# A change to a kernel

A Trainium2 kernel in Tile. Each change is traced through the code before it is run; then its result is given, and at the end why.

## The inputs

From the reference program:

~~~python
D_MODEL = 1024
BATCH = 1
SEQ = 512
DEPTH = 1
CHUNK = 64
Q_BLOCK = 128
PLE_DIM = 256
D_MIX = D_MODEL
D_ATTN = D_MIX // 2
D_CONV = D_MIX - D_ATTN
N_HEADS_A = 4
HEAD_DIM_V = D_ATTN // N_HEADS_A
HEAD_DIM_QK = HEAD_DIM_V // 2
CONV_WIDTH = 3
N_IN_PARTS = 8
D_IN = 4 * D_ATTN + 4 * D_CONV
EPS = 1e-6
SUBLN_EPS = 1e-5
DEPTH_2 = 2
N_MIXERS = 2
FOURIER_GROUPS = 4
FOURIER_GROUP_DIM = D_MODEL // FOURIER_GROUPS
RET_HEADS = 4
RET_QK_DIM = D_MODEL // RET_HEADS
RET_V_DIM = 2 * RET_QK_DIM
RET_CHUNK = 128
ROPE_BASE = 10000.0
D_FF = -(-8 * D_MODEL // (3 * 256)) * 256
_drawn_inputs = setup_inputs
def setup_inputs(seed=0):
    out = dict(first_inputs(seed))
    for name, value in second_inputs(seed + 1).items():
        if name != "x":
            out[name + "_2"] = value
    return out
def setup_inputs(seed=0):
    import zlib
    import numpy as np
    out = dict(_drawn_inputs(seed))
    spreads = {}
    factors = {'lambda_k1': 4.164,
     'lambda_q2': 4.39,
     'subln_gain': 6.354,
     'post_norm_gain': 4.275,
     'ple_norm_gain': 7.597,
     'b_ada_2': 5.312,
     'norm_mix_g_2': 44.333,
     'norm_ffn_g_2': 8.0,
     'final_norm_g_2': 8.049,
     'b_ada_final_2': 4.289}
    for name, (base, spread) in spreads.items():
        noise = np.random.default_rng([zlib.crc32(name.encode()), seed]).standard_normal(out[name].shape)
        drawn = base * np.exp(spread * noise) if base else spread * noise
        out[name] = __import__('jax').numpy.asarray(drawn.astype(out[name].dtype))
    for name, factor in factors.items():
        out[name] = (out[name] * factor).astype(out[name].dtype)
    return out
~~~

## The kernel

This version passes the check below. Parts that the changes do not touch are left out, as marked.

~~~python
import math
import numpy as np
import concourse.bacc as bacc
import concourse.bass as bass
import concourse.tile as tile
from concourse import mybir
from concourse.bass_utils import run_bass_kernel_spmd
F32 = mybir.dt.float32
R = mybir.dt.float32r
BF = mybir.dt.bfloat16
AF = mybir.ActivationFunctionType
ALU = mybir.AluOpType
AXX = mybir.AxisListType.X
D = 1024
T = 512
KD = 8
FT = 22
NEG = -3.0e38
VEC_SIZES = [
    ("pre", 8), ("post", 8), ("pleg", 8), ("subln", 1), ("conv", 12), ("bada", 112),
    ("nmix", 16), ("nffn", 16), ("nfin", 8), ("mask", 1), ("nmask", 1),
]
VEC = {}
# ... lines 24 to 27 left out
NVEC = _o
N_ADA = 112
N_CHUNK = 2 + 32 + 8 + 8 + 3 + 8 + 44 + 22 + 48 + 16 + 44 + 22
FOUR_FIRST = 2 + 32 + 8 + 8 + 3
FOUR = range(FOUR_FIRST, FOUR_FIRST + 8)
class Prog:
    def __init__(self, nc, tc, io, pools):
        self.nc, self.tc, self.io = nc, tc, io
        self.sb, self.tp, self.sp, self.cp, self.pp = pools
        self.n = 0
        self.plan = []
        self.pos = 0
        self.raw = {}
        self.wt = {}
        self.n_dma = 0
        self.n_prep = 0
        self.ahead = 4
        self.cur = -1
        self.hold = False
        self.raw_ahead = 3
        self.ada_dma = 0
        self.ada_done = 0
        self.ada_raw = {}
        self.ada_credit = 0.0
        self.ada_rate = 0.0
        self.ada_limit = N_ADA
    def name(self, s):
        self.n += 1
        return f"{s}{self.n}"
    def big(self, shape=(128, 2, 512), dt=F32, name="b"):
        return self.sb.tile(list(shape), dt, tag="b", name=self.name(name))
    def tmp(self, shape=(128, 512), dt=F32, name="t"):
        return self.tp.tile(list(shape), dt, tag="t", name=self.name(name))
    def small(self, w, name="s"):
        return self.sp.tile([128, w], F32, tag="s", name=self.name(name))
    def const(self, shape, name, dt=F32):
        return self.cp.tile(list(shape), dt, tag=name, name=name)
    def bank(self, name="ps"):
        return self.pp.tile([128, 512], F32, tag="ps", name=self.name(name))
    def dma_to(self, upto):
        nc = self.nc
        while self.n_dma < min(upto, N_CHUNK):
            t = self.big((128, 1024), F32, "raw")
            nc.sync.dma_start(t, self.io["ws"][self.n_dma])
            self.raw[self.n_dma] = t
            self.n_dma += 1
    def prep(self):
        nc = self.nc
        c = self.n_prep
        self.dma_to(c + 1)
        raw = self.raw.pop(c)
        if c in FOUR:
            comb = self.big((128, 4, 2, 128), F32, "comb")
            rv = raw.rearrange("p (g a c) -> p g a c", g=4, a=2)
            nc.vector.scalar_tensor_tensor(
                comb[:, :, 0, :], rv[:, :, 1, :], self.vec("mask", 0), rv[:, :, 0, :], ALU.mult, ALU.add)
            nc.vector.scalar_tensor_tensor(
                comb[:, :, 1, :], rv[:, :, 0, :], self.vec("nmask", 0), rv[:, :, 1, :], ALU.mult, ALU.add)
            raw = comb.rearrange("p g a c -> p (g a c)")
        H = self.big((128, 1024), R, "wh")
        L = self.big((128, 1024), R, "wl")
        nc.scalar.copy(H, raw)
        nc.vector.tensor_tensor(L, raw, H.bitcast(F32), op=ALU.subtract)
        self.wt[c] = (H, L)
        self.n_prep += 1
        self.dma_to(c + 1 + self.raw_ahead)
    def touch(self, c):
        self.cur = c
        while self.n_prep <= c:
            self.prep()
        self.wt.pop(c - 6, None)
        if not self.hold:
            self.tick()
    def tick(self):
        if self.n_prep < min(self.cur + 1 + self.ahead, N_CHUNK):
            self.prep()
        self.ada_credit += self.ada_rate
        while self.ada_credit >= 1.0:
            self.ada_credit -= 1.0
            self.ada_step()
    def block(self, key, width=1):
        c, b = divmod(self.pos, 8)
        assert b + width <= 8
        if b == 0:
            self.touch(c)
        for i in range(width):
            self.plan.append(key + (i,) if width > 1 else key)
        self.pos += width
        H, L = self.wt[c]
        s = slice(b * 128, (b + width) * 128)
        return H[:, s], L[:, s]
    def pad_chunk(self):
        while self.pos % 8:
            self.plan.append(None)
            self.pos += 1
    def ada_load(self, upto):
        while self.ada_dma < min(upto, N_ADA):
            t = self.big((128, 1024), F32, "ada")
            self.nc.sync.dma_start(t, self.io["wada"][self.ada_dma])
            self.ada_raw[self.ada_dma] = t
            self.ada_dma += 1
    def ada_step(self):
        n = self.ada_done
        if n >= self.ada_limit:
            return
        self.ada_load(n + 1)
        junk = self.tmp((128, 1024), BF, "junk")
        self.nc.vector.tensor_tensor_reduce(
            out=junk, in0=self.ada_raw.pop(n), in1=self.cact, scale=1.0, scalar=0.0,
            op0=ALU.mult, op1=ALU.add, accum_out=self.mod[:, n:n + 1])
        self.ada_done += 1
        self.ada_load(min(n + 3, self.ada_limit))
    def ada_need(self, upto):
        while self.ada_done < upto:
            self.ada_step()
    def mod_bias(self, a, b):
        self.ada_need(b)
        self.nc.vector.tensor_tensor(self.mod[:, a:b], self.mod[:, a:b], self.vecs[:, VEC["bada"] + a:VEC["bada"] + b], op=ALU.add)
    def mod_gain(self, name, sc, gain):
        g = self.const((128, 8), name)
        self.nc.vector.scalar_tensor_tensor(g, self.mod[:, sc:sc + 8], 1.0, gain, ALU.add, ALU.mult)
        return g
    def vec(self, name, i):
        o = VEC[name] + i
        return self.vecs[:, o:o + 1]
    def mm3(self, ps, w, r, first, last):
        te = self.nc.tensor
        te.matmul(ps, w[0], r[0], start=first, stop=False)
        te.matmul(ps, w[0], r[1], start=False, stop=False)
        te.matmul(ps, w[1], r[0], start=False, stop=last)
    def split(self, H, L, src, scale=None):
        nc = self.nc
        if scale is None:
            nc.scalar.copy(H, src)
            nc.vector.tensor_tensor(L, src, H.bitcast(F32), op=ALU.subtract)
        else:
            nc.scalar.mul(H, src, scale)
            nc.vector.scalar_tensor_tensor(L, src, scale, H.bitcast(F32), ALU.mult, ALU.subtract)
    def hl(self, t, sl=slice(None)):
        return t[:, 0, sl], t[:, 1, sl]
    def rstd(self, out, parts, dim, eps):
# ... lines 169 to 171 left out
        ps = self.bank("st")
# ... lines 173 to 178 left out
        nc.scalar.activation(out, pv, AF.Sqrt, bias=eps, scale=1.0 / dim)
        nc.vector.reciprocal(out, out)
    def gemm_group(self, name, ms, ks, rhs, nk=None):
        ps = {m: self.bank() for m in ms}
        nk = len(ks)
        for i, k in enumerate(ks):
            for m in ms:
                w = self.block((name, k, m))
                self.mm3(ps[m], w, rhs(k), i == 0, i == nk - 1)
        return ps
    def gemm_tile(self, name, m, ks, rhs):
        ps = self.bank()
        nk = len(ks)
        for i, k in enumerate(ks):
            w = self.block((name, k, m))
            self.mm3(ps, w, rhs(k), i == 0, i == nk - 1)
        return ps
class Norm:
    def __init__(self, p, x, gain, shift, eps, view=None):
        self.p, self.x, self.gain, self.shift, self.eps = p, x, gain, shift, eps
        self.view = view or (lambda ap, hf: ap if hf is None else ap[:, hf * 256:(hf + 1) * 256])
        self.acc = p.tmp(name="acc")
        self.rs = None
        self.cnt = {}
        self.last = {}
    def add(self, k, hf=None):
        p, nc = self.p, self.p.nc
        c = self.cnt.get(hf, 0)
        self.cnt[hf] = c + 1
        src = self.view(self.x(k), hf)
        acc = self.view(self.acc, hf)
        if c == 0:
            nc.scalar.square(acc, src)
            return
        sq = p.tmp(name="sq")
        dst = self.view(sq, hf)
        nc.scalar.square(dst, src)
        if c == KD - 1:
            self.last[hf] = dst
        else:
            nc.vector.tensor_tensor(acc, acc, dst, op=ALU.add)
    def stat(self, hf=None):
        p = self.p
        if self.rs is None:
            self.rs = p.tmp(name="rstd")
        out = self.view(self.rs, hf)
        p.rstd(out, [self.view(self.acc, hf), self.last[hf]], D, self.eps)
    def normed(self, k, hf=None):
        p, nc = self.p, self.p.nc
        t = p.tmp(name="nt")
        tv = self.view(t, hf)
        nc.vector.scalar_tensor_tensor(
            tv, self.view(self.x(k), hf), self.gain[:, k:k + 1], self.view(self.rs, hf), ALU.mult, ALU.mult)
        return tv
    def make(self, h, k, hf=None):
        p, nc = self.p, self.p.nc
        tv = self.normed(k, hf)
        H, L = self.view(h[k][:, 0, :], hf), self.view(h[k][:, 1, :], hf)
        if self.shift is None:
            p.split(H, L, tv)
        else:
            sh = self.shift[:, k:k + 1]
            nc.scalar.activation(H, tv, AF.Identity, bias=sh, scale=1.0)
            nc.vector.scalar_tensor_tensor(L, tv, sh, H.bitcast(F32), ALU.add, ALU.subtract)
def emit(nc, tc, io):
    with (
        tc.tile_pool(name="big", bufs=43) as sb,
        tc.tile_pool(name="tmp", bufs=11) as tp,
        tc.tile_pool(name="small", bufs=16) as sp,
        tc.tile_pool(name="const", bufs=1) as cp,
        tc.tile_pool(name="psum", bufs=8, space=bass.MemoryType.PSUM) as pp,
        tc.manual_schedule(),
    ):
        p = Prog(nc, tc, io, (sb, tp, sp, cp, pp))
        body(p)
        assert p.pos == N_CHUNK * 8, (p.pos, N_CHUNK * 8)
        assert p.ada_done == N_ADA
        return p.plan
def body(p):
    nc, io = p.nc, p.io
    V, S, TE = nc.vector, nc.scalar, nc.tensor
    pT = p.big(name="pT")
    nc.sync.dma_start(pT, io["pT"])
    p.dma_to(1)
    p.vecs = p.const((128, NVEC), "vecs")
    nc.sync.dma_start(p.vecs, io["vecs"])
    xp = []
    for i in range(4):
        t = p.big(name="x")
        nc.sync.dma_start(t, io["xT"][:, 2 * i:2 * i + 2, :])
        xp.append(t)
        if i == 1:
            p.dma_to(2)
    x0 = lambda k: xp[k // 2][:, k % 2, :]
    craw = p.big((128, 1024), F32, "craw")
    nc.sync.dma_start(craw, io["crep"])
    misc = p.const((128, 256 + 256), "misc")
    nc.sync.dma_start(misc, io["misc"])
    ident = misc[:, 0:128]
    p.dma_to(2 + p.raw_ahead)
    p.ones = p.const((128, 128), "ones")
    V.memset(p.ones, 1.0)
    eps6 = p.const((128, 1), "eps6")
    V.memset(eps6, 1e-6)
    eps5 = p.const((128, 1), "eps5")
    V.memset(eps5, 1e-5)
    p.mod = p.const((128, N_ADA), "mod")
    KS = list(range(KD))
    ph = [p.big(dt=R, name="ph") for _ in range(2)]
    p.split(*p.hl(ph[0]), pT[:, 0, :])
    p.prep()
    p.split(*p.hl(ph[1]), pT[:, 1, :])
    p.hold = True
    nrm = Norm(p, x0, p.vecs[:, VEC["pre"]:VEC["pre"] + 8], None, eps6)
    ev = [p.big(name="e") for _ in range(4)]
    e = lambda k: ev[k // 2][:, k % 2, :]
    ple = Norm(p, e, p.vecs[:, VEC["pleg"]:VEC["pleg"] + 8], None, eps6)
    h = [p.big(dt=R, name="h") for _ in range(KD)]
    for m in range(8):
        ps = p.gemm_tile("w_ple_proj", m, [0, 1], lambda k: p.hl(ph[k]))
        V.tensor_copy(e(m), ps)
        ple.add(m)
        if m == 0:
            p.prep()
        nrm.add(m)
    nrm.stat()
    p.prep()
    for k in range(KD):
        nrm.make(h, k)
        if k % 2:
            p.prep()
    ple.stat()
    for k in range(KD):
        V.scalar_tensor_tensor(e(k), e(k), ple.gain[:, k:k + 1], ple.rs, ALU.mult, ALU.mult)
    p.hold = False
    hr = lambda k: p.hl(h[k])
    p.cact = p.const((128, 1024), "cact")
    S.activation(p.cact, craw, AF.Silu)
    p.ada_rate = 0.85
    p.ada_load(2)
    lm = misc[:, 256:512].rearrange("p (a b) -> p a b", a=4)
    lprod = p.tmp((128, 128), name="lp")
    V.tensor_tensor(lprod.rearrange("p (a b) -> p a b", a=2), lm[:, 0:2, :], lm[:, 2:4, :], op=ALU.mult)
    lsum = p.small(2, "ls")
    V.tensor_reduce(lsum, lprod.rearrange("p (a b) -> p a b", a=2), axis=AXX, op=ALU.add)
    lam = p.const((128, 2), "lam")
    S.activation(lsum, lsum, AF.Exp)
    V.memset(lam[:, 0:1], 1.0)
    V.scalar_tensor_tensor(lam[:, 1:2], lsum[:, 1:2], -0.2, lsum[:, 0:1], ALU.add, ALU.subtract)
    sg08 = p.const((128, 1), "sg08")
    V.tensor_scalar_mul(sg08, p.vec("subln", 0), 0.8)
    QK = {}
    def qk_evac(name, hd, ps):
        t = p.big(dt=R, name=name)
        H, L = p.hl(t)
        p.split(H, L, ps, 0.125 if name == "q" else None)
        QK[name, hd] = t
    W_Q, W_K, W_V, W_ZA, W_B, W_C, W_U, W_ZC = (4 * i for i in range(8))
    ps = p.gemm_group("w_in", [W_Q, W_K, W_Q + 1, W_K + 1], KS, hr)
    qk_evac("q", 0, ps[W_Q])
    qk_evac("k", 0, ps[W_K])
    qk_evac("q", 1, ps[W_Q + 1])
    qk_evac("k", 1, ps[W_K + 1])
    strips = [p.big(name="strip") for _ in range(2)]
    for i in range(2):
        nc.sync.dma_start(strips[i], io["strip"][:, 2 * i:2 * i + 2, :])
    def vproj(name, m0, center, between):
        ps = [p.bank("v") for _ in range(4)]
        for k in range(KD):
            w = p.block((name, k, m0), 4)
            for s in range(4):
                p.mm3(ps[s], p.hl(h[k], slice(s * 128, s * 128 + 128)), w, k == 0, k == KD - 1)
            if between:
                between(k)
        out = []
        for s in range(4):
            t = p.big(dt=R, name="v")
            H, L = p.hl(t)
            if center:
                c = p.tmp(name="vc")
                sm = p.small(1, "vs")
                S.activation(c, ps[s], AF.Copy, accum_out=sm)
                S.mul(sm, sm, -1.0 / 512.0)
                S.activation(H, ps[s], AF.Identity, bias=sm, scale=1.0)
# ... lines 363 to 392 left out
        V.tensor_tensor(sm, sm, lam, op=ALU.mult)
# ... lines 394 to 401 left out
        ps = p.bank("tr")
# ... lines 403 to 406 left out
        src = ps[:, 0:128 * lo].rearrange("p (j c) -> p j c", j=lo)
        cs = slice(128 * i, 128 * i + 128)
# ... lines 409 to 416 left out
        ps = p.bank("pv")
# ... lines 418 to 436 left out
    first = merged + [[("c", 0), ("c", 1)]]
    second = [
        [("a", 2, 0), ("a", 2, 1)], [("a", 2, 2), ("b", 2, 0), ("b", 2, 1)], [("a", 2, 3), ("b", 2, 2)],
        [("a", 3, 0), ("a", 3, 1), ("b", 2, 3)], [("a", 3, 2), ("b", 3, 0), ("b", 3, 1), ("c", 2)],
        [("a", 3, 3), ("b", 3, 2)], [("b", 3, 3)], [("c", 3)],
    ]
    def run_units(us):
        for u in us:
            {"a": att_a, "b": att_b, "c": att_c}[u[0]](*u[1:])
# ... lines 446 to 454 left out
        ps = p.gemm_tile("w_in", base + j, KS, hr)
# ... lines 456 to 504 left out
    for hd in range(4):
        t = p.tmp(name="an")
        V.scalar_tensor_tensor(t, at(hd), sg08, held["rs", hd], ALU.mult, ALU.mult)
        V.tensor_tensor(t, t, held["za", hd // 2][:, hd % 2, :], op=ALU.mult)
        mixed[hd] = p.big(dt=R, name="mix")
        p.split(*p.hl(mixed[hd]), t)
    mr = lambda k: p.hl(mixed[k])
    mx = [p.big(name="mx") for _ in range(4)]
    mxv = lambda k: mx[k // 2][:, k % 2, :]
    post = Norm(p, mxv, p.vecs[:, VEC["post"]:VEC["post"] + 8], None, eps6)
    KO = [4, 5, 6, 7, 0, 1, 2, 3]
    ps = p.gemm_group("w_out", [0, 1, 2, 3], KO, mr)
    for m in range(4):
        V.tensor_copy(mxv(m), ps[m])
        for hf in range(2):
            post.add(m, hf)
    xh = [p.big(dt=R, name="xh") for _ in range(KD)]
    def mix_evac(m, hf, ps):
        V.tensor_copy(post.view(mxv(m), hf), ps)
    def make_x(k, hf):
        t = post.normed(k, hf)
        xv = post.view(x(k), hf)
        V.tensor_tensor(xv, xv, t, op=ALU.add)
        p.split(post.view(xh[k][:, 0, :], hf), post.view(xh[k][:, 1, :], hf), xv)
    xr = lambda k: p.hl(xh[k])
    dummy = p.const((128, 1), "dummy")
    def tail(name, ms, ks, rhs, evac, norm, make):
        blocks = {}
        p.hold = True
        def half(m, hf):
            ps = p.bank("tl")
            for i, k in enumerate(ks):
                if hf == 0:
                    blocks[k, m] = p.block((name, k, m))
                r = rhs(k)
                p.mm3(ps[:, :256], blocks[k, m], (norm.view(r[0], hf), norm.view(r[1], hf)), i == 0, i == len(ks) - 1)
            return ps[:, :256]
        n = len(ms)
        for i, m in enumerate(ms):
            evac(m, 0, half(m, 0))
            norm.add(m, 0)
            if i != n - 1:
                p.tick()
        per = [0] + [KD * (i + 1) // (n - 1) - KD * i // (n - 1) for i in range(n - 1)]
        k0 = 0
        for i, m in enumerate(ms):
            ps = half(m, 1)
            if i == 0:
                S.activation(dummy, eps6, AF.Sqrt)
            if i == 1:
                norm.stat(0)
            evac(m, 1, ps)
            norm.add(m, 1)
            for k in range(k0, k0 + per[i]):
                make(k, 0)
            k0 += per[i]
        p.hold = False
    def head(name, ms, h, norm, make):
        ps = {m: p.bank("hd") for m in ms}
        blocks = {}
        p.hold = True
        for k in range(KD):
            for m in ms:
                blocks[k, m] = p.block((name, k, m))
                p.mm3(ps[m][:, 0:256], blocks[k, m], p.hl(h[k], slice(0, 256)), k == 0, k == KD - 1)
            if k == 1:
                norm.stat(1)
            if k >= 3:
                make(k - 3, 1)
        for k in range(KD - 3, KD):
            make(k, 1)
        for k in range(KD):
            for m in ms:
                p.mm3(ps[m][:, 256:512], blocks[k, m], p.hl(h[k], slice(256, 512)), k == 0, k == KD - 1)
            if k % 2:
                p.tick()
        p.hold = False
        return ps
    tail("w_out", [4, 5, 6, 7], KO, mr, mix_evac, post, make_x)
    def gate_evac(m, hf, ps, view):
        t = p.tmp(name="gt")
        tv = view(t, hf)
        S.activation(tv, ps, AF.Sigmoid)
        V.tensor_tensor(tv, tv, view(e(m), hf), op=ALU.mult)
        xv = view(x(m), hf)
        V.tensor_tensor(xv, xv, tv, op=ALU.add)
    p.mod_bias(0, 16)
    G = p.mod_gain("G0", 8, p.vecs[:, VEC["nmix"]:VEC["nmix"] + 8])
    def inter(ap, hf):
        if hf is None:
            return ap
        return ap.rearrange("p (a b c) -> p b a c", a=2, b=2)[:, hf]
    n0 = Norm(p, x, G, p.mod[:, 0:8], eps6, view=inter)
    ps = head("w_ple_gate", [0, 1, 2, 3], xh, post, make_x)
    for m in range(4):
        gate_evac(m, None, ps[m], lambda ap, hf: ap)
        for hf in range(2):
            n0.add(m, hf)
    hpm = [p.big((128, 2, 2, 256), R, "hpm") for _ in range(KD)]
    def make_pm(k, hf):
        t = n0.normed(k, hf)
        sh = n0.shift[:, k:k + 1]
        t2 = p.tmp((128, 2, 2, 128), F32, "t2")
        S.activation(t2[:, 0], t, AF.Identity, bias=sh, scale=1.0)
        cs = slice(128 * hf, 128 * hf + 128)
        V.tensor_tensor(t2[:, 1, 0], t2[:, 0, 0], t2[:, 0, 1], op=ALU.add)
        V.tensor_tensor(t2[:, 1, 1], t2[:, 0, 0], t2[:, 0, 1], op=ALU.subtract)
        p.split(hpm[k][:, 0, :, cs], hpm[k][:, 1, :, cs], t2[:, 1])
    def gate_tail(m, hf, ps):
        gate_evac(m, hf, ps.rearrange("p (a c) -> p a c", a=2), inter)
    tail("w_ple_gate", [4, 5, 6, 7], KS, xr, gate_tail, n0, make_pm)
    tf = [p.block(("dft", j, 0), 2) for j in range(2)]
    UH = {}
    UL = {}
    def stage1(s):
        for pm in range(2):
            UH[pm, s] = p.big((128, 2, 4, 128), R, "UH")
            UL[pm, s] = p.big((128, 2, 4, 128), R, "UL")
        for gq in range(2):
            for pm in range(2):
                ps = p.bank("f1")
                for gi in range(2):
                    g = gq * 2 + gi
                    for j in range(2):
                        t = hpm[2 * g + j]
                        w = (t[:, 0, pm, 128 * s:128 * s + 128], t[:, 1, pm, 128 * s:128 * s + 128])
                        p.mm3(ps[:, 256 * gi:256 * gi + 256], w, tf[j], j == 0, j == 1)
                src = ps.rearrange("p (g a c) -> p a g c", g=2, a=2)
                p.split(UH[pm, s][:, :, 2 * gq:2 * gq + 2, :], UL[pm, s][:, :, 2 * gq:2 * gq + 2, :], src)
    stage1(0)
    n0.stat(1)
    for k in range(KD):
        make_pm(k, 1)
        if k in (3, 7):
            p.tick()
    stage1(1)
    tt = {}
    for eo in range(2):
        for cs in range(2):
            for s in range(2):
                tt[eo, cs, s] = p.block(("dftt", 4 * eo + 2 * cs + s, 0), 2)
    p.pad_chunk()
    f = [p.big(dt=R, name="f") for _ in range(8)]
    fps = p.bank("f128")
    for eo in range(2):
        for s in range(2):
            w = tuple(u[eo, s].rearrange("p a g c -> p (a g c)")[:, 512:1024].rearrange("p (m q) -> p m q", q=4)[:, :, 0]
                      for u in (UH, UL))
            p.mm3(fps[:, 256 * eo:256 * eo + 256], w, tt[eo, 0, s], s == 0, s == 1)
    f128 = p.tmp(name="f128")
    for g in range(4):
        for ab in range(2):
            ps = p.bank("f2")
            for eo in range(2):
                for s in range(2):
                    w = (UH[eo, s][:, ab, g, :], UL[eo, s][:, ab, g, :])
                    p.mm3(ps[:, 256 * eo:256 * eo + 256], w, tt[eo, ab, s], s == 0, s == 1)
            t = f[2 * g + ab]
            ov = lambda i, t=t: t[:, i, :].rearrange("p (t e) -> p e t", e=2)
            p.split(ov(0), ov(1), ps.rearrange("p (e t) -> p e t", e=2))
            if ab == 1:
                src = fps[32 * g:32 * g + 1].rearrange("p (e t) -> p e t", e=2)
                p.split(ov(0)[0:1], ov(1)[0:1], src)
            else:
                p.tick()
    fr = lambda k: p.hl(f[k])
    p.mod_bias(16, 48)
    def res_evac(gcol):
        def ev_(m, hf, ps):
            xv = x(m) if hf is None else x(m)[:, hf * 256:(hf + 1) * 256]
            V.scalar_tensor_tensor(xv, ps, p.mod[:, gcol + m:gcol + m + 1], xv, ALU.mult, ALU.add)
        return ev_
    class Four:
        pass
    def four_group(ms):
        ps = {m: p.bank() for m in ms}
        bl = {}
        for m in ms:
            for k in range(KD):
                bl[k, m] = p.block(("four", k, m))
        for k in range(KD):
            for m in ms:
                p.mm3(ps[m], bl[k, m], fr(k), k == 0, k == KD - 1)
        return ps
    nf = []
    G1 = p.mod_gain("G1", 32, p.vecs[:, VEC["nffn"]:VEC["nffn"] + 8])
    n1 = Norm(p, x, G1, p.mod[:, 24:32], eps6)
    ev1 = res_evac(16)
    for ms in ((0, 1), (2, 3)):
        ps = four_group(ms)
        for m in ms:
            ev1(m, None, ps[m])
            for hf in range(2):
                n1.add(m, hf)
    def layer_tail(name, ms, ks, rhs, ev_, norm):
        hh = [p.big(dt=R, name="h") for _ in range(KD)]
        make = lambda k, hf: norm.make(hh, k, hf)
        tail(name, ms, ks, rhs, ev_, norm, make)
        return hh, make
    def ffn(layer, h, norm, make, gcol, next_norm):
        name_in, name_out = f"ffn_in{layer}", f"ffn_out{layer}"
        hrr = lambda k: p.hl(h[k])
        hid = {}
        def pair_evac(m, pg, pu):
            t = p.tmp(name="sg")
            S.activation(t, pg, AF.Silu)
            V.tensor_tensor(t, pu, t, op=ALU.mult)
            hid[m] = p.big(dt=R, name="hid")
            p.split(*p.hl(hid[m]), t)
        ps = head(name_in, [0, FT, 1, FT + 1], h, norm, make)
        pair_evac(0, ps[0], ps[FT])
        pair_evac(1, ps[1], ps[FT + 1])
        ev_ = res_evac(gcol)
        hdr = lambda k: p.hl(hid[k])
        nh = FT // 2
        for half in range(2):
            for m in range(half * nh, half * nh + nh):
                if m in hid:
                    continue
                pg = p.gemm_tile(name_in, m, KS, hrr)
                pu = p.gemm_tile(name_in, FT + m, KS, hrr)
                pair_evac(m, pg, pu)
            ks = list(range(half * nh, half * nh + nh))
            if half == 1:
                nn = next_norm()
            ps = p.gemm_group(name_out, [0, 1, 2, 3], ks, hdr)
            for m in range(4):
                ev_(m, None, ps[m])
                if half == 1:
                    for hf in range(2):
                        nn.add(m, hf)
            if half == 0:
                for m in range(4, 8):
                    ev_(m, None, p.gemm_tile(name_out, m, ks, hdr))
            else:
                return nn, ks, hdr, ev_, name_out
    hh, make = layer_tail("four", [4, 5, 6, 7], KS, fr, ev1, n1)
    def norm2():
        p.mod_bias(48, 64)
        G2 = p.mod_gain("G2", 56, p.vecs[:, VEC["nmix"] + 8:VEC["nmix"] + 16])
        return Norm(p, x, G2, p.mod[:, 48:56], eps6)
    n2, ks, hdr, ev_, nm = ffn(0, hh, n1, make, 40, norm2)
    hh, make2 = layer_tail(nm, [4, 5, 6, 7], ks, hdr, ev_, n2)
# ... lines 748 to 757 left out
    for hd in range(4):
# ... lines 759 to 785 left out
        def scores(j):
            ps = p.bank("rs")
            for d in range(2):
                p.mm3(ps, p.hl(kk[d], slice(128 * j, 128 * j + 128)), p.hl(q[d]), d == 0, d == 1)
            t = p.tmp(name="sd")
            V.tensor_tensor(t, ps, strip[:, 384 - 128 * j:896 - 128 * j], op=ALU.mult)
            o = p.big(dt=R, name="sd")
            p.split(*p.hl(o), t)
            sd.append(o)
        def between(k):
            if k in (4, 5, 6, 7):
                scores(k - 4)
        vv = vproj("ret_in", 16 + 4 * hd, True, between)
        sgt = [p.big(name="sgt") for _ in range(2)]
        def gtile(d):
            ps = p.gemm_tile("ret_in", 32 + 4 * hd + d, KS, hrr)
            S.activation(sgt[d // 2][:, d % 2, :], ps, AF.Silu)
# ... lines 803 to 821 left out
        rs = p.tmp(name="rrs")
# ... lines 823 to 834 left out
        if hd % 2 == 1:
            ks = list(range(4 * hd - 4, 4 * hd + 4))
            orr = lambda k: p.hl(outs[k])
            ps = p.gemm_group("ret_out", [0, 1, 2, 3], ks, orr)
            for m in range(4):
                evr(m, None, ps[m])
                if hd == 3:
                    for hf in range(2):
                        n3.add(m, hf)
            if hd == 1:
                for m in range(4, 8):
                    evr(m, None, p.gemm_tile("ret_out", m, ks, orr))
                for k in ks:
                    outs.pop(k)
    hh, make3 = layer_tail("ret_out", [4, 5, 6, 7], ks, orr, evr, n3)
    def norm4():
        p.mod_bias(96, 112)
        G4 = p.mod_gain("G4", 104, p.vecs[:, VEC["nfin"]:VEC["nfin"] + 8])
        return Norm(p, x, G4, p.mod[:, 96:104], eps6)
    n4, ks, hdr, ev_, nm = ffn(1, hh, n3, make3, 88, norm4)
    ot = {}
    def make_out(k, hf):
        t = n4.normed(k, hf)
        if k % 2 == 0:
            ot[hf] = p.tmp((128, 2, 256), F32, "o")
        S.activation(ot[hf][:, k % 2, :], t, AF.Identity, bias=n4.shift[:, k:k + 1], scale=1.0)
        if k % 2 == 1:
            nc.sync.dma_start(io["out"][:, k - 1:k + 1, 256 * hf:256 * hf + 256], ot[hf])
    tail(nm, [4, 5, 6, 7], ks, hdr, ev_, n4, make_out)
    n4.stat(1)
    for k in range(KD):
        make_out(k, 1)
def const_tables():
    f64 = np.float64
    pidx = np.arange(128)[:, None]
    c = np.arange(512)[None, :]
    strip = np.empty((128, 4, 512), np.float32)
    slopes = np.exp2(-8.0 * np.arange(1, 5, dtype=np.float32) / 4).astype(np.float32)
    for hd in range(4):
        dist = np.abs(pidx + 384 - c).astype(np.float32)
        s = -slopes[hd] * dist
        blocked = (c >= 384) & ((c - 384) // 64 > pidx // 64)
        strip[:, hd, :] = np.where(blocked, np.float32(-1e30), s)
    half = 128
    inv = (10000.0 ** (-np.arange(half, dtype=f64) / half))
    ang = inv[:, None] * np.arange(T, dtype=f64)[None, :]
    rope = np.stack([np.cos(ang), np.sin(ang)], axis=1).astype(np.float32)
    lg = np.log1p(-np.exp2(-5.0 - np.arange(4, dtype=f64)))
    ret = np.empty((4, 128, 896), np.float32)
    diff = np.arange(896)[None, :] - 384 - pidx
    for hd in range(4):
        fw = np.exp(lg[hd] * np.abs(diff))
        bw = np.exp(lg[3 - hd] * np.abs(diff))
        ret[hd] = (np.where(diff >= 0, fw, bw) / 16.0).astype(np.float32)
    j = np.arange(256, dtype=f64)[:, None]
    kk = np.arange(129, dtype=f64)[None, :]
    ph = 2.0 * np.pi * ((j * kk) % 256) / 256.0
    dft = np.concatenate([np.cos(ph[:, :128]), np.cos(ph[:, 128:129]), np.sin(ph[:, 1:128])], axis=1).astype(np.float32)
    s = np.arange(256, dtype=f64)[:, None]
    tt = np.arange(256, dtype=f64)[None, :]
    tabs = []
    for eo in range(2):
        ph = 2.0 * np.pi * ((s * (2 * tt + eo)) % 512) / 512.0
        for fn in (np.cos, np.sin):
            tabs.append(fn(ph) / math.sqrt(512.0 * 256.0))
    dftt = np.concatenate(tabs, axis=0).astype(np.float32)
    return strip, rope, ret, dft, dftt
def pack(plan, mats):
    ws = np.zeros((N_CHUNK, 128, 1024), np.float32)
    for i, key in enumerate(plan):
# ... lines 905 to 907 left out
        name, k, m = key[:3]
        if len(key) > 3:
            m = m + key[3]
        if name == "four":
            g, ab = divmod(k, 2)
            rows = g * 256 + (np.arange(128) if ab == 0 else np.concatenate([[128], np.arange(255, 128, -1)]))
            ws[c, :, b * 128:(b + 1) * 128] = mats["four"][rows, m * 128:(m + 1) * 128]
        else:
            ws[c, :, b * 128:(b + 1) * 128] = mats[name][k * 128:(k + 1) * 128, m * 128:(m + 1) * 128]
    return ws
def cols(a):
    return np.ascontiguousarray(np.asarray(a, np.float32).reshape(-1, 128).T)
def kernel(x, p, pre_norm_gain, w_in, lambda_q1, lambda_k1, lambda_q2, lambda_k2, subln_gain, conv_w,
           w_out, post_norm_gain, w_ple_proj, ple_norm_gain, w_ple_gate, c_2, w_ada_2, b_ada_2,
           norm_mix_g_2, norm_ffn_g_2, w_fourier_out_2, w_ret_in_2, w_ret_out_2, w_ffn_in_2,
           w_ffn_out_2, final_norm_g_2, w_ada_final_2, b_ada_final_2):
    nc = bacc.Bacc("TRN2", target_bir_lowering=False, num_devices=1)
    shapes = {
        "xT": (128, 8, 512), "pT": (128, 2, 512), "vecs": (128, NVEC), "misc": (128, 512),
        "crep": (128, 1024), "wada": (N_ADA, 128, 1024), "ws": (N_CHUNK, 128, 1024),
        "strip": (128, 4, 512), "rope": (128, 2, 512), "ret": (4, 128, 896),
    }
    io = {n: nc.dram_tensor(n, s, F32, kind="ExternalInput").ap() for n, s in shapes.items()}
    io["out"] = nc.dram_tensor("out", (128, 8, 512), F32, kind="ExternalOutput").ap()
    with tile.TileContext(nc) as tc:
        plan = emit(nc, tc, io)
    a = lambda v: np.asarray(v)
    strip, rope, ret, dft, dftt = const_tables()
    ffn_in, ffn_out = a(w_ffn_in_2), a(w_ffn_out_2)
# ... lines 937 to 940 left out
    }
    mask = np.ones((128, 1), np.float32)
    mask[0] = 0.0
    vec_parts = [
        cols(pre_norm_gain), cols(post_norm_gain), cols(ple_norm_gain), cols(subln_gain), cols(conv_w),
        np.concatenate([cols(b_ada_2), cols(b_ada_final_2)], axis=1),
        cols(norm_mix_g_2), cols(norm_ffn_g_2), cols(final_norm_g_2), mask, -mask,
    ]
    lamv = np.concatenate([a(v).reshape(1, 64) for v in (lambda_q1, lambda_q2, lambda_k1, lambda_k2)], axis=1)
    misc = np.concatenate([np.eye(128, dtype=np.float32), np.zeros((128, 128), np.float32),
                           np.broadcast_to(lamv, (128, 256))], axis=1)
    wada = np.concatenate([a(w_ada_2)[0], a(w_ada_2)[1], a(w_ada_final_2)], axis=1)
    arrays = {
        "xT": np.ascontiguousarray(a(x)[0].T.reshape(8, 128, 512).transpose(1, 0, 2)),
        "pT": np.ascontiguousarray(a(p)[0, 0].T.reshape(2, 128, 512).transpose(1, 0, 2)),
        "vecs": np.ascontiguousarray(np.concatenate(vec_parts, axis=1)),
        "misc": np.ascontiguousarray(misc),
        "crep": np.ascontiguousarray(np.broadcast_to(a(c_2), (128, 1024))),
        "wada": np.ascontiguousarray(wada.T).reshape(N_ADA, 128, 1024),
        "ws": pack(plan, mats),
        "strip": strip, "rope": rope, "ret": ret,
    }
    r = run_bass_kernel_spmd(nc, [arrays], core_ids=[0])
    out = np.asarray(r.results[0]["out"])
    return np.ascontiguousarray(out.transpose(1, 0, 2).reshape(1024, 512).T).reshape(1, 512, 1024)
~~~

## The check

Each version is built for the chip and then run in the instruction-level simulator with its race detector on. The run must end, and the outputs must be finite and agree with the reference within bounds. A version can fail by a data race, a semaphore race, a deadlock, NaN or inf, wrong values, a read of memory that it has not written, or a refusal by the build. The simulator fills memory that was never written with NaN and refuses most reads of bytes that still belong to an earlier tile. Tile gives a tile its slot at its first write; tiles of one tag take their slots in the order in which the code first writes them, while other ready work may be reordered; a deadlock over slots is found when the kernel is built. The race detector takes semaphore waits and drains, with what follows from them, as order. Queue order serves between TensorE's matmuls and transposes, except in the row-tile case below; on another engine it does not order a compute instruction's write after an earlier compute instruction's read, whatever the distance. It also counts as data races, when nothing orders them, two engines on one PSUM bank and 32-partition quadrant, reads included; two matmuls from different row tiles of one tiling mode into one bank and quadrant; and two Pool instructions in which different Q7 cores both read or both write the same 16 partitions, the cores being counted from each operand's start partition. A wait on an engine's compute instruction covers its earlier compute instructions. Most reads of SBUF or PSUM bytes last written under another tensor's name are refused, padding included.

## Change 1, to the kernel above

~~~diff
--- before.py
+++ after.py
@@ -41,7 +41,7 @@
         self.wt = {}
         self.n_dma = 0
         self.n_prep = 0
-        self.ahead = 4
+        self.ahead = 5
         self.cur = -1
         self.hold = False
         self.raw_ahead = 3
@@ -98,9 +98,13 @@
         self.wt.pop(c - 6, None)
         if not self.hold:
             self.tick()
-    def tick(self):
+    def tick(self, ada=True):
         if self.n_prep < min(self.cur + 1 + self.ahead, N_CHUNK):
             self.prep()
+            if ada and self.n_prep < min(self.cur + self.ahead - 1, N_CHUNK):
+                self.prep()
+        if not ada:
+            return
         self.ada_credit += self.ada_rate
         while self.ada_credit >= 1.0:
             self.ada_credit -= 1.0
@@ -230,16 +234,33 @@
         nc.vector.scalar_tensor_tensor(
             tv, self.view(self.x(k), hf), self.gain[:, k:k + 1], self.view(self.rs, hf), ALU.mult, ALU.mult)
         return tv
-    def make(self, h, k, hf=None):
+    def stages(self, h, hf=None):
         p, nc = self.p, self.p.nc
-        tv = self.normed(k, hf)
-        H, L = self.view(h[k][:, 0, :], hf), self.view(h[k][:, 1, :], hf)
-        if self.shift is None:
-            p.split(H, L, tv)
-        else:
-            sh = self.shift[:, k:k + 1]
-            nc.scalar.activation(H, tv, AF.Identity, bias=sh, scale=1.0)
-            nc.vector.scalar_tensor_tensor(L, tv, sh, H.bitcast(F32), ALU.add, ALU.subtract)
+        got = {}
+        def first(k):
+            got[k] = self.normed(k, hf)
+        def second(k):
+            tv = got.pop(k)
+            H, L = self.view(h[k][:, 0, :], hf), self.view(h[k][:, 1, :], hf)
+            if self.shift is None:
+                p.split(H, L, tv)
+            else:
+                sh = self.shift[:, k:k + 1]
+                nc.scalar.activation(H, tv, AF.Identity, bias=sh, scale=1.0)
+                nc.vector.scalar_tensor_tensor(L, tv, sh, H.bitcast(F32), ALU.add, ALU.subtract)
+        return [first, second]
+class Pipe:
+    def __init__(self, stages, n=KD):
+        self.stages, self.n, self.i = stages, n, 0
+    def step(self, count=1):
+        for _ in range(count):
+            for s, fn in enumerate(self.stages):
+                if 0 <= self.i - s < self.n:
+                    fn(self.i - s)
+            self.i += 1
+    def finish(self):
+        while self.i < self.n + len(self.stages) - 1:
+            self.step()
 def emit(nc, tc, io):
     with (
         tc.tile_pool(name="big", bufs=43) as sb,
@@ -258,8 +279,22 @@
     nc, io = p.nc, p.io
     V, S, TE = nc.vector, nc.scalar, nc.tensor
     pT = p.big(name="pT")
-    nc.sync.dma_start(pT, io["pT"])
-    p.dma_to(1)
+    nc.sync.dma_start(pT[:, 0, :], io["pT"][:, 0, :])
+    c0 = p.big((128, 1024), F32, "raw")
+    nc.sync.dma_start(c0[:, 0:512], io["ws"][0, :, 0:512])
+    nc.sync.dma_start(pT[:, 1, :], io["pT"][:, 1, :])
+    nc.sync.dma_start(c0[:, 512:1024], io["ws"][0, :, 512:1024])
+    p.n_dma = 1
+    xn = []
+    for i in range(4):
+        t = p.big((128, 1024), F32, "xn")
+        nc.sync.dma_start(t, io["xN"][:, i, :])
+        xn.append(t)
+        if i == 2:
+            p.dma_to(2)
+    misc = p.const((128, 256 + 256), "misc")
+    nc.sync.dma_start(misc, io["misc"])
+    ident = misc[:, 0:128]
     p.vecs = p.const((128, NVEC), "vecs")
     nc.sync.dma_start(p.vecs, io["vecs"])
     xp = []
@@ -267,15 +302,10 @@
         t = p.big(name="x")
         nc.sync.dma_start(t, io["xT"][:, 2 * i:2 * i + 2, :])
         xp.append(t)
-        if i == 1:
-            p.dma_to(2)
+        p.dma_to(3 + i)
     x0 = lambda k: xp[k // 2][:, k % 2, :]
     craw = p.big((128, 1024), F32, "craw")
     nc.sync.dma_start(craw, io["crep"])
-    misc = p.const((128, 256 + 256), "misc")
-    nc.sync.dma_start(misc, io["misc"])
-    ident = misc[:, 0:128]
-    p.dma_to(2 + p.raw_ahead)
     p.ones = p.const((128, 128), "ones")
     V.memset(p.ones, 1.0)
     eps6 = p.const((128, 1), "eps6")
@@ -285,37 +315,60 @@
     p.mod = p.const((128, N_ADA), "mod")
     KS = list(range(KD))
     ph = [p.big(dt=R, name="ph") for _ in range(2)]
-    p.split(*p.hl(ph[0]), pT[:, 0, :])
-    p.prep()
-    p.split(*p.hl(ph[1]), pT[:, 1, :])
+    W0 = (p.big((128, 1024), R, "wh"), p.big((128, 1024), R, "wl"))
+    for i in range(2):
+        p.split(*p.hl(ph[i]), pT[:, i, :])
+        cs = slice(512 * i, 512 * i + 512)
+        p.split(W0[0][:, cs], W0[1][:, cs], c0[:, cs])
+    p.wt[0] = W0
+    p.n_prep = 1
     p.hold = True
     nrm = Norm(p, x0, p.vecs[:, VEC["pre"]:VEC["pre"] + 8], None, eps6)
     ev = [p.big(name="e") for _ in range(4)]
     e = lambda k: ev[k // 2][:, k % 2, :]
     ple = Norm(p, e, p.vecs[:, VEC["pleg"]:VEC["pleg"] + 8], None, eps6)
     h = [p.big(dt=R, name="h") for _ in range(KD)]
+    hp = Pipe(nrm.stages(h))
+    ssq = p.small(4, "ssq")
+    diag = p.tmp(name="diag")
     for m in range(8):
         ps = p.gemm_tile("w_ple_proj", m, [0, 1], lambda k: p.hl(ph[k]))
-        V.tensor_copy(e(m), ps)
-        ple.add(m)
+        S.copy(e(m), ps)
         if m == 0:
             p.prep()
-        nrm.add(m)
-    nrm.stat()
+        if m in (1, 2, 3, 4):
+            junk = p.tmp((128, 1024), BF, "junk")
+            S.activation(junk, xn[m - 1], AF.Square, accum_out=ssq[:, m - 1:m])
+        if m == 4:
+            S.activation(ssq, ssq, AF.Sqrt, bias=eps6, scale=1.0 / D)
+            V.reciprocal(ssq, ssq)
+            for j in range(4):
+                V.tensor_scalar_mul(diag[:, 128 * j:128 * j + 128], ident, ssq[:, j:j + 1])
+            p.prep()
+        if m == 6:
+            nrm.rs = p.bank("rsb")
+            TE.matmul(nrm.rs, p.ones, diag, start=True, stop=True)
+    hp.step(3)
     p.prep()
-    for k in range(KD):
-        nrm.make(h, k)
-        if k % 2:
-            p.prep()
-    ple.stat()
-    for k in range(KD):
-        V.scalar_tensor_tensor(e(k), e(k), ple.gain[:, k:k + 1], ple.rs, ALU.mult, ALU.mult)
+    hp.step(2)
+    for m in range(4):
+        ple.add(m)
+    hp.step(2)
+    p.prep()
+    hp.finish()
+    for m in range(4, 8):
+        ple.add(m)
+    p.prep()
     p.hold = False
     hr = lambda k: p.hl(h[k])
     p.cact = p.const((128, 1024), "cact")
-    S.activation(p.cact, craw, AF.Silu)
-    p.ada_rate = 0.85
-    p.ada_load(2)
+    p.ada_rate = 0.9
+    def after_head():
+        ple.stat()
+        S.activation(p.cact, craw, AF.Silu)
+        p.ada_load(2)
+        for k in range(KD):
+            V.scalar_tensor_tensor(e(k), e(k), ple.gain[:, k:k + 1], ple.rs, ALU.mult, ALU.mult)
     lm = misc[:, 256:512].rearrange("p (a b) -> p a b", a=4)
     lprod = p.tmp((128, 128), name="lp")
     V.tensor_tensor(lprod.rearrange("p (a b) -> p a b", a=2), lm[:, 0:2, :], lm[:, 2:4, :], op=ALU.mult)
@@ -339,6 +392,7 @@
     qk_evac("k", 0, ps[W_K])
     qk_evac("q", 1, ps[W_Q + 1])
     qk_evac("k", 1, ps[W_K + 1])
+    after_head()
     strips = [p.big(name="strip") for _ in range(2)]
     for i in range(2):
         nc.sync.dma_start(strips[i], io["strip"][:, 2 * i:2 * i + 2, :])
@@ -521,11 +575,14 @@
     xh = [p.big(dt=R, name="xh") for _ in range(KD)]
     def mix_evac(m, hf, ps):
         V.tensor_copy(post.view(mxv(m), hf), ps)
-    def make_x(k, hf):
-        t = post.normed(k, hf)
-        xv = post.view(x(k), hf)
-        V.tensor_tensor(xv, xv, t, op=ALU.add)
-        p.split(post.view(xh[k][:, 0, :], hf), post.view(xh[k][:, 1, :], hf), xv)
+    def make_x(hf):
+        def first(k):
+            t = post.normed(k, hf)
+            xv = post.view(x(k), hf)
+            V.tensor_tensor(xv, xv, t, op=ALU.add)
+        def second(k):
+            p.split(post.view(xh[k][:, 0, :], hf), post.view(xh[k][:, 1, :], hf), post.view(x(k), hf))
+        return [first, second]
     xr = lambda k: p.hl(xh[k])
     dummy = p.const((128, 1), "dummy")
     def tail(name, ms, ks, rhs, evac, norm, make):
@@ -543,41 +600,39 @@
         for i, m in enumerate(ms):
             evac(m, 0, half(m, 0))
             norm.add(m, 0)
-            if i != n - 1:
-                p.tick()
-        per = [0] + [KD * (i + 1) // (n - 1) - KD * i // (n - 1) for i in range(n - 1)]
-        k0 = 0
+            if i < 2:
+                p.tick(False)
+        pipe = Pipe(make(0))
         for i, m in enumerate(ms):
             ps = half(m, 1)
             if i == 0:
                 S.activation(dummy, eps6, AF.Sqrt)
-            if i == 1:
                 norm.stat(0)
             evac(m, 1, ps)
             norm.add(m, 1)
-            for k in range(k0, k0 + per[i]):
-                make(k, 0)
-            k0 += per[i]
+            if i > 0:
+                pipe.step(3)
+        pipe.finish()
         p.hold = False
     def head(name, ms, h, norm, make):
         ps = {m: p.bank("hd") for m in ms}
         blocks = {}
         p.hold = True
+        pipe = Pipe(make(1))
         for k in range(KD):
             for m in ms:
                 blocks[k, m] = p.block((name, k, m))
                 p.mm3(ps[m][:, 0:256], blocks[k, m], p.hl(h[k], slice(0, 256)), k == 0, k == KD - 1)
-            if k == 1:
+            if k == 2:
                 norm.stat(1)
-            if k >= 3:
-                make(k - 3, 1)
-        for k in range(KD - 3, KD):
-            make(k, 1)
+        pipe.step(4)
         for k in range(KD):
             for m in ms:
                 p.mm3(ps[m][:, 256:512], blocks[k, m], p.hl(h[k], slice(256, 512)), k == 0, k == KD - 1)
+            pipe.step(2)
             if k % 2:
-                p.tick()
+                p.tick(False)
+        pipe.finish()
         p.hold = False
         return ps
     tail("w_out", [4, 5, 6, 7], KO, mr, mix_evac, post, make_x)
@@ -601,72 +656,91 @@
         for hf in range(2):
             n0.add(m, hf)
     hpm = [p.big((128, 2, 2, 256), R, "hpm") for _ in range(KD)]
-    def make_pm(k, hf):
-        t = n0.normed(k, hf)
-        sh = n0.shift[:, k:k + 1]
-        t2 = p.tmp((128, 2, 2, 128), F32, "t2")
-        S.activation(t2[:, 0], t, AF.Identity, bias=sh, scale=1.0)
+    def make_pm(hf):
         cs = slice(128 * hf, 128 * hf + 128)
-        V.tensor_tensor(t2[:, 1, 0], t2[:, 0, 0], t2[:, 0, 1], op=ALU.add)
-        V.tensor_tensor(t2[:, 1, 1], t2[:, 0, 0], t2[:, 0, 1], op=ALU.subtract)
-        p.split(hpm[k][:, 0, :, cs], hpm[k][:, 1, :, cs], t2[:, 1])
+        got = {}
+        def first(k):
+            t = n0.normed(k, hf)
+            t2 = p.tmp((128, 2, 2, 128), F32, "t2")
+            S.activation(t2[:, 0], t, AF.Identity, bias=n0.shift[:, k:k + 1], scale=1.0)
+            got[k] = t2
+        def second(k):
+            t2 = got[k]
+            V.tensor_tensor(t2[:, 1, 0], t2[:, 0, 0], t2[:, 0, 1], op=ALU.add)
+            V.tensor_tensor(t2[:, 1, 1], t2[:, 0, 0], t2[:, 0, 1], op=ALU.subtract)
+            S.copy(hpm[k][:, 0, :, cs], t2[:, 1])
+        def third(k):
+            t2 = got.pop(k)
+            V.tensor_tensor(hpm[k][:, 1, :, cs], t2[:, 1], hpm[k][:, 0, :, cs].bitcast(F32), op=ALU.subtract)
+        return [first, second, third]
     def gate_tail(m, hf, ps):
         gate_evac(m, hf, ps.rearrange("p (a c) -> p a c", a=2), inter)
     tail("w_ple_gate", [4, 5, 6, 7], KS, xr, gate_tail, n0, make_pm)
     tf = [p.block(("dft", j, 0), 2) for j in range(2)]
     UH = {}
     UL = {}
-    def stage1(s):
+    def stage1(s, gq):
+        if gq == 0:
+            for pm in range(2):
+                UH[pm, s] = p.big((128, 2, 4, 128), R, "UH")
+                UL[pm, s] = p.big((128, 2, 4, 128), R, "UL")
         for pm in range(2):
-            UH[pm, s] = p.big((128, 2, 4, 128), R, "UH")
-            UL[pm, s] = p.big((128, 2, 4, 128), R, "UL")
-        for gq in range(2):
-            for pm in range(2):
-                ps = p.bank("f1")
-                for gi in range(2):
-                    g = gq * 2 + gi
-                    for j in range(2):
-                        t = hpm[2 * g + j]
-                        w = (t[:, 0, pm, 128 * s:128 * s + 128], t[:, 1, pm, 128 * s:128 * s + 128])
-                        p.mm3(ps[:, 256 * gi:256 * gi + 256], w, tf[j], j == 0, j == 1)
-                src = ps.rearrange("p (g a c) -> p a g c", g=2, a=2)
-                p.split(UH[pm, s][:, :, 2 * gq:2 * gq + 2, :], UL[pm, s][:, :, 2 * gq:2 * gq + 2, :], src)
-    stage1(0)
+            ps = p.bank("f1")
+            for gi in range(2):
+                g = gq * 2 + gi
+                for j in range(2):
+                    t = hpm[2 * g + j]
+                    w = (t[:, 0, pm, 128 * s:128 * s + 128], t[:, 1, pm, 128 * s:128 * s + 128])
+                    p.mm3(ps[:, 256 * gi:256 * gi + 256], w, tf[j], j == 0, j == 1)
+            src = ps.rearrange("p (g a c) -> p a g c", g=2, a=2)
+            p.split(UH[pm, s][:, :, 2 * gq:2 * gq + 2, :], UL[pm, s][:, :, 2 * gq:2 * gq + 2, :], src)
+    stage1(0, 0)
     n0.stat(1)
-    for k in range(KD):
-        make_pm(k, 1)
-        if k in (3, 7):
-            p.tick()
-    stage1(1)
+    stage1(0, 1)
+    pipe = Pipe(make_pm(1))
+    pipe.step(3)
     tt = {}
     for eo in range(2):
         for cs in range(2):
             for s in range(2):
                 tt[eo, cs, s] = p.block(("dftt", 4 * eo + 2 * cs + s, 0), 2)
     p.pad_chunk()
+    fps = {}
+    def stage2(g, ab, s):
+        if s == 0:
+            fps[g, ab] = p.bank("f2")
+        for eo in range(2):
+            w = (UH[eo, s][:, ab, g, :], UL[eo, s][:, ab, g, :])
+            p.mm3(fps[g, ab][:, 256 * eo:256 * eo + 256], w, tt[eo, ab, s], s == 0 and eo == 0, s == 1)
     f = [p.big(dt=R, name="f") for _ in range(8)]
-    fps = p.bank("f128")
+    def stage2_evac(g, ab):
+        t = f[2 * g + ab]
+        ov = lambda i: t[:, i, :].rearrange("p (t e) -> p e t", e=2)
+        p.split(ov(0), ov(1), fps.pop((g, ab)).rearrange("p (e t) -> p e t", e=2))
+        if ab == 1:
+            src = fps["n"][32 * g:32 * g + 1].rearrange("p (e t) -> p e t", e=2)
+            p.split(ov(0)[0:1], ov(1)[0:1], src)
+    for g in range(2):
+        for ab in range(2):
+            stage2(g, ab, 0)
+    pipe.step(2)
+    stage1(1, 0)
+    pipe.finish()
+    stage1(1, 1)
+    fps["n"] = p.bank("f128")
     for eo in range(2):
         for s in range(2):
             w = tuple(u[eo, s].rearrange("p a g c -> p (a g c)")[:, 512:1024].rearrange("p (m q) -> p m q", q=4)[:, :, 0]
                       for u in (UH, UL))
-            p.mm3(fps[:, 256 * eo:256 * eo + 256], w, tt[eo, 0, s], s == 0, s == 1)
-    f128 = p.tmp(name="f128")
+            p.mm3(fps["n"][:, 256 * eo:256 * eo + 256], w, tt[eo, 0, s], s == 0 and eo == 0, s == 1)
     for g in range(4):
         for ab in range(2):
-            ps = p.bank("f2")
-            for eo in range(2):
-                for s in range(2):
-                    w = (UH[eo, s][:, ab, g, :], UL[eo, s][:, ab, g, :])
-                    p.mm3(ps[:, 256 * eo:256 * eo + 256], w, tt[eo, ab, s], s == 0, s == 1)
-            t = f[2 * g + ab]
-            ov = lambda i, t=t: t[:, i, :].rearrange("p (t e) -> p e t", e=2)
-            p.split(ov(0), ov(1), ps.rearrange("p (e t) -> p e t", e=2))
-            if ab == 1:
-                src = fps[32 * g:32 * g + 1].rearrange("p (e t) -> p e t", e=2)
-                p.split(ov(0)[0:1], ov(1)[0:1], src)
-            else:
-                p.tick()
+            if g >= 2:
+                stage2(g, ab, 0)
+            stage2(g, ab, 1)
+            stage2_evac(g, ab)
+            if ab == 0:
+                p.tick(False)
     fr = lambda k: p.hl(f[k])
     p.mod_bias(16, 48)
     def res_evac(gcol):
@@ -698,7 +772,7 @@
                 n1.add(m, hf)
     def layer_tail(name, ms, ks, rhs, ev_, norm):
         hh = [p.big(dt=R, name="h") for _ in range(KD)]
-        make = lambda k, hf: norm.make(hh, k, hf)
+        make = lambda hf: norm.stages(hh, hf)
         tail(name, ms, ks, rhs, ev_, norm, make)
         return hh, make
     def ffn(layer, h, norm, make, gcol, next_norm):
@@ -853,17 +927,20 @@
         return Norm(p, x, G4, p.mod[:, 96:104], eps6)
     n4, ks, hdr, ev_, nm = ffn(1, hh, n3, make3, 88, norm4)
     ot = {}
-    def make_out(k, hf):
-        t = n4.normed(k, hf)
-        if k % 2 == 0:
-            ot[hf] = p.tmp((128, 2, 256), F32, "o")
-        S.activation(ot[hf][:, k % 2, :], t, AF.Identity, bias=n4.shift[:, k:k + 1], scale=1.0)
-        if k % 2 == 1:
-            nc.sync.dma_start(io["out"][:, k - 1:k + 1, 256 * hf:256 * hf + 256], ot[hf])
+    def make_out(hf):
+        got = {}
+        def first(k):
+            got[k] = n4.normed(k, hf)
+        def second(k):
+            if k % 2 == 0:
+                ot[hf] = p.tmp((128, 2, 256), F32, "o")
+            S.activation(ot[hf][:, k % 2, :], got.pop(k), AF.Identity, bias=n4.shift[:, k:k + 1], scale=1.0)
+            if k % 2 == 1:
+                nc.sync.dma_start(io["out"][:, k - 1:k + 1, 256 * hf:256 * hf + 256], ot[hf])
+        return [first, second]
     tail(nm, [4, 5, 6, 7], ks, hdr, ev_, n4, make_out)
     n4.stat(1)
-    for k in range(KD):
-        make_out(k, 1)
+    Pipe(make_out(1)).finish()
 def const_tables():
     f64 = np.float64
     pidx = np.arange(128)[:, None]
@@ -923,7 +1000,7 @@
            w_ffn_out_2, final_norm_g_2, w_ada_final_2, b_ada_final_2):
     nc = bacc.Bacc("TRN2", target_bir_lowering=False, num_devices=1)
     shapes = {
-        "xT": (128, 8, 512), "pT": (128, 2, 512), "vecs": (128, NVEC), "misc": (128, 512),
+        "xT": (128, 8, 512), "xN": (128, 4, 1024), "pT": (128, 2, 512), "vecs": (128, NVEC), "misc": (128, 512),
         "crep": (128, 1024), "wada": (N_ADA, 128, 1024), "ws": (N_CHUNK, 128, 1024),
         "strip": (128, 4, 512), "rope": (128, 2, 512), "ret": (4, 128, 896),
     }
@@ -952,6 +1029,7 @@
     wada = np.concatenate([a(w_ada_2)[0], a(w_ada_2)[1], a(w_ada_final_2)], axis=1)
     arrays = {
         "xT": np.ascontiguousarray(a(x)[0].T.reshape(8, 128, 512).transpose(1, 0, 2)),
+        "xN": np.ascontiguousarray(a(x)[0].reshape(4, 128, 1024).transpose(1, 0, 2)),
         "pT": np.ascontiguousarray(a(p)[0, 0].T.reshape(2, 128, 512).transpose(1, 0, 2)),
         "vecs": np.ascontiguousarray(np.concatenate(vec_parts, axis=1)),
         "misc": np.ascontiguousarray(misc),
~~~

### Trace

1. The diff, hunk by hunk.
 - `Prog`: `ahead` goes 4 to 5. `tick(ada=True)` may call `prep()` twice, and `tick(False)` skips the ada part (tag "b" slots).
 - `Norm.make` becomes `stages`, two closures driven by the new `Pipe`.
 - Start of `body`: `pT` and chunk 0 (`c0`) are loaded in halves. Four `xn` tiles come from the new input `xN`. `misc` moves earlier.
 - First norm: `ssq` (small), `diag` (tmp) and `nrm.rs` as a PSUM bank from `TE.matmul(nrm.rs, p.ones, diag, ...)`. `e(m)` is evacuated by `S.copy`.
 - `p.cact`'s activation, `ple.stat()` and `p.ada_load(2)` move into `after_head()`, called after the q/k evacuations. `ada_rate` becomes 0.9.
 - `make_x`, `tail` and `head` use pipes. `stat` moves, and the ticks are without ada.
 - `make_pm` becomes three stages. `stage1(s, gq)` and `stage2(g, ab, s)` interleave with them over `hpm`, `UH`, `UL` and the banks "f1", "f2" and "f128".
 - `layer_tail` and `make_out` are adapted. The host adds `xN`.

2. Loads at the start. The matmul `w_ple_proj` uses `p.wt[0] = W0`. Trip i=0 splits `c0[:, 0:512]` and trip i=1 splits `c0[:, 512:1024]`, so both halves of H and L are written. `n_prep = 1` and `n_dma = 1` agree, and `prep()` for c=1 finds `raw[1]` from `p.dma_to(2)` at i == 2. This closes on those lines.

3. `xN` layout: `a(x)[0].reshape(4, 128, 1024).transpose(1, 0, 2)` gives `[p, i, d]` for token 128*i+p. `accum_out=ssq[:, m - 1:m]` for m = 1..4 fills columns 0..3 with sums of squares per token. At m == 4 the fourth column is written before the `Sqrt` reads all four. `misc` is loaded before `ident` is used, and `eps6` is set before the loop. The product `ones.T @ diag` puts token 128*j+c's rstd in column 128*j+c of every partition, which is the layout `self.view(self.rs, None)` needs.

4. Is the PSUM operand in `normed` legal? `x(k)` and the gain are in SBUF and `rs` is the only tensor input from PSUM. The Trainium skill allows a VectorE instruction one PSUM tensor input. Legal.

5. `ada` during the first `w_in` group. After the head, `p.hold = False`, then `p.cact = p.const((128, 1024), "cact")` allocates the tile without writing it, and `p.ada_rate = 0.9` is set. The write, `S.activation(p.cact, craw, AF.Silu)`, is now inside `after_head()`. Between definition and call stands `ps = p.gemm_group("w_in", ...)`. Does anything there read `cact`?
 `w_ple_proj` took 8*2 = 16 blocks, chunks 0 and 1, so `pos` = 16. The group takes 4*8 = 32 blocks, chunks 2 to 5. Each chunk start runs `self.touch(c)`, and with `hold` False that runs `self.tick()`, where `ada` defaults to True.

6. Credits by hand, starting from 0.0 (the rate was 0.0 until here):
 - chunk 2: credit 0.9, no step.
 - chunk 3: credit 1.8, one `ada_step`, 0.8 left.
 - chunk 4: 1.7, a second step, 0.7 left.
 - chunk 5: 1.6, a third step.
 In the first step n = 0, below `ada_limit` = 112, so there is no early return. `self.ada_load(n + 1)` brings the raw tile, and `tensor_tensor_reduce(... in1=self.cact ...)` reads all 1024 columns of `cact`. Its only writer comes after `qk_evac("k", 1, ...)` through `after_head()`. The tag "cact" is its own in the const pool, so no other tile supplies those bytes. In the code before, the activation preceded `p.ada_rate = 0.85`. Because the writer is later in program order, it becomes a write after these reads and cannot be scheduled ahead of them. Three reads of a never-written tile follow on every schedule.

7. `head` pipe. `pipe.step(4)` runs second(0), (1), (2) before the second-half loop. Trip k=0 reads h[0] and then steps to second(4), trip k=1 steps to second(6), and trip k=2 to second(7). Each h[k] is made before its read. `stat(1)` at k == 2 precedes the pipe. Sound.

8. `tail` pipe. In the first loop `norm.add(m, 0)` reaches the count of KD, so `last[0]` exists before `norm.stat(0)` at i == 0. Steps of 3 at i = 1, 2, 3 make nine, and 2 + 8 - 1 = 9 closes the two-stage form; `finish()` completes the three-stage form.

9. Fourier pipe, three stages. `pipe.step(3)` runs i = 0, 1, 2 and `pipe.step(2)` runs i = 3, 4. At i = 4 the calls are first(4), second(3), third(2). Then `stage1(1, 0)` runs with g = 0, 1, reading `hpm[2 * g + j]`, that is hpm[0] to hpm[3], at columns 128:256 of both halves. `third(3)`, which writes `hpm[3][:, 1, :, 128:256]`, belongs to i = 5, reached only in the later `pipe.finish()`. So the low part of hpm[3] is read before any write under its name: a second fault of the same kind, much later.

10. PSUM flags in `stage2`. `s == 0 and eo == 0` starts the bank and clears the bits of all 512 columns. eo = 1 then finds clear bits and overwrites. On the chip the s = 1 matmuls add. The Trainium skill describes `first_mm` clearing the whole 2 KiB bank. Banks: four "f2" held, plus "f1" tiles in rotation and later "f128", within eight.

11. Tag "b" slots near the first fault: x 4, craw 1, e 4, h 8, weight pairs for about six chunks 12, raw 3, ada 3, q/k 4, which is 39 of 43. No cycle over slots shows there before `cact` is met. The `tmp` tiles at that point (the `ple` accumulator and last square, junk, `lprod`) are few against 11. `rstd` is partly left out and is not needed for the finding.

12. Weighing. The first fault met is the read of `cact` by `ada_step` at chunk 3, before its `Silu` write. It is certain on every schedule and rests on printed lines. The read of hpm[3]'s low half is also certain but later. NaN would be the consequence if the read were let through, yet the check refuses such a read itself. The forecast is a read of memory never written.

Verdict before the run: it reads memory that it has not written, or goes out of bounds (chance of passing: 2 in 100).

### Result

The version read memory that it had not written, or went out of bounds.

~~~text
RuntimeError: Attempt to read data for sbuf tensor cact_304 (id: 79) accessed memory that's uninitialized
~~~

## Why change 1 failed

Another version passed the same check. Against the failing version:

~~~diff
--- before.py
+++ after.py
@@ -362,11 +362,11 @@
     p.hold = False
     hr = lambda k: p.hl(h[k])
     p.cact = p.const((128, 1024), "cact")
-    p.ada_rate = 0.9
     def after_head():
         ple.stat()
         S.activation(p.cact, craw, AF.Silu)
         p.ada_load(2)
+        p.ada_rate = 0.9
         for k in range(KD):
             V.scalar_tensor_tensor(e(k), e(k), ple.gain[:, k:k + 1], ple.rs, ALU.mult, ALU.mult)
     lm = misc[:, 256:512].rearrange("p (a b) -> p a b", a=4)
@@ -711,7 +711,7 @@
             fps[g, ab] = p.bank("f2")
         for eo in range(2):
             w = (UH[eo, s][:, ab, g, :], UL[eo, s][:, ab, g, :])
-            p.mm3(fps[g, ab][:, 256 * eo:256 * eo + 256], w, tt[eo, ab, s], s == 0 and eo == 0, s == 1)
+            p.mm3(fps[g, ab][:, 256 * eo:256 * eo + 256], w, tt[eo, ab, s], s == 0 and eo == 0, s == 1 and eo == 1)
     f = [p.big(dt=R, name="f") for _ in range(8)]
     def stage2_evac(g, ab):
         t = f[2 * g + ab]
@@ -723,7 +723,7 @@
     for g in range(2):
         for ab in range(2):
             stage2(g, ab, 0)
-    pipe.step(2)
+    pipe.step(3)
     stage1(1, 0)
     pipe.finish()
     stage1(1, 1)
@@ -732,7 +732,7 @@
         for s in range(2):
             w = tuple(u[eo, s].rearrange("p a g c -> p (a g c)")[:, 512:1024].rearrange("p (m q) -> p m q", q=4)[:, :, 0]
                       for u in (UH, UL))
-            p.mm3(fps["n"][:, 256 * eo:256 * eo + 256], w, tt[eo, 0, s], s == 0 and eo == 0, s == 1)
+            p.mm3(fps["n"][:, 256 * eo:256 * eo + 256], w, tt[eo, 0, s], s == 0 and eo == 0, s == 1 and eo == 1)
     for g in range(4):
         for ab in range(2):
             if g >= 2:
~~~

The change moved `S.activation(p.cact, craw, AF.Silu)`, the only writer of `cact`, into `after_head()`, called after `qk_evac("k", 1, ps[W_K + 1])`. It left `p.ada_rate = 0.9` before `p.gemm_group("w_in", ...)`.

That group takes 32 blocks from position 16, chunks 2 to 5. Each `touch` runs `tick()` with `ada=True`. The credit is 0.9 at chunk 2 and 1.8 at chunk 3, so `ada_step` runs there and reads all of `cact` through `in1=self.cact`. Chunks 4 and 5 (1.7, 1.6) give two more reads. The writer comes later in program order, so the first read meets unwritten bytes, as the message says of `cact_304`. The kernel before the change ran the activation ahead of `p.ada_rate = 0.85`, and that order protected it.

The deciding rule, that a read of unwritten memory is refused, comes from the check and the message.

The repair moves the rate behind the activation. Until then it stays 0.0, no credit accrues and no step runs. This cures the order and does not only silence the check.

A chip would be harmed: the code shows `mod` columns 0 to 2 reduced against whatever SBUF held, giving wrong modulation (not run).

The trace in hindsight. The forecast was right, and step 6 decided it: its credits 0.9, 1.8, 1.7 and 1.6 recount correctly, with three `ada_step` calls.

Step 9's second fault also recounts: five pipe steps end with `third(2)`, while `stage1(1, 0)` reads `hpm[3]`, whose low half waits for `third(3)`. The passing version does not have it, since `pipe.step(3)` there reaches `third(3)` first. The run stopped at `cact`, so that fault was not run on its own.

Step 11's "about six chunks" is near at chunk 3: chunks 3 to 7 are prepared and still to be read, and chunk 2's matmuls come just before in program order; the total is a rough sum that the result does not test. The build got through to the simulator, which settles the doubt about slots. `rstd` was left out, but the finding did not rest on it.

To carry over. When the only writer of a tile is moved into a function called later, check every background consumer, such as a credit-driven step inside `tick`, that can fire between the old place and the call; count its first firing by hand.
